# A change to a kernel

A Trainium2 kernel in raw Bass. Each change is traced through the code before it is run; then its result is given, and at the end why.

## The inputs

From the reference program:

~~~python
D_MODEL = 1024
BATCH = 1
SEQ = 256
DEPTH = 2
N_BRANCH = 4
ROPE_THETA = 500000.0
NORM_EPS = 1e-6
NEG_INF = -1e30
QBLOCK = 128
MAX_POS_OFFSET = 1024
A_GROUPS = 4
A_GROUP_DIM = 64
A_WIDTH = A_GROUPS * A_GROUP_DIM
A_CHUNK = 128
B_HEADS = 4
B_HEAD_DIM = 64
B_WIDTH = B_HEADS * B_HEAD_DIM
B_ROT_DIM = B_HEAD_DIM // 4
MOBA_BLOCK = 256
MOBA_TOPK = 3
MOBA_QCHUNK = 64
C_HEADS = 4
C_Q_RANK = 192
C_KV_RANK = 128
C_NOPE_DIM = 64
C_ROPE_DIM = 32
C_V_DIM = 64
C_QK_DIM = C_NOPE_DIM + C_ROPE_DIM
C_WIDTH = C_HEADS * C_V_DIM
D_WIDTH = 256
D_CONV = 31
FFN_DIM = 2816
N_EXPERTS = 8
TOP_K = 2
EXPERT_DIM = 1408
EXPERT_ROWS = 512
N_DENSE = (DEPTH + 1) // 2
N_MOE = DEPTH // 2
GATE_COLS = N_BRANCH * D_MODEL
A_COLS = 2 * A_WIDTH
B_COLS = 3 * B_WIDTH
C_COLS = C_Q_RANK + C_KV_RANK + C_ROPE_DIM
D_COLS = 2 * D_WIDTH
IN_COLS = GATE_COLS + A_COLS + B_COLS + C_COLS + D_COLS
kernel_name = 'hybrid_gated_gmlp_moba_mla_conv_moe_trunk'
~~~

The reference program's inputs, by name, type and shape:

~~~text
x: float32 [1, 256, 1024]
positions: int32 [1, 256]
attn_norm: float32 [2, 1024]
ffn_norm: float32 [2, 1024]
w_in: float32 [2, 1024, 6240]
a_ln_g: float32 [2, 256]
a_ln_b: float32 [2, 256]
a_ws: float32 [2, 4, 128, 128]
a_bs: float32 [2, 4, 128]
b_qn: float32 [2, 64]
b_kn: float32 [2, 64]
c_cq_norm: float32 [2, 192]
c_ckv_norm: float32 [2, 128]
c_w_uq: float32 [2, 192, 384]
c_w_ukv: float32 [2, 128, 512]
c_qn: float32 [2, 96]
c_kn: float32 [2, 96]
d_conv_w: float32 [2, 31, 256]
d_conv_b: float32 [2, 256]
d_ln_g: float32 [2, 256]
d_ln_b: float32 [2, 256]
w_branch: float32 [2, 4, 256, 1024]
w_out: float32 [2, 1024, 1024]
ffn_w_gate: float32 [1, 1024, 2816]
ffn_w_up: float32 [1, 1024, 2816]
ffn_w_down: float32 [1, 2816, 1024]
moe_router: float32 [1, 1024, 8]
moe_router_b: float32 [1, 8]
moe_w_gate: float32 [1, 8, 1024, 1408]
moe_w_up: float32 [1, 8, 1024, 1408]
moe_w_down: float32 [1, 8, 1408, 1024]
~~~

## The kernel

This version passes the check below. Parts that the changes do not touch are left out, as marked.

~~~python
from contextlib import ExitStack
import numpy as np
import concourse.bass as bass
from concourse import mybir
F32 = mybir.dt.float32
F32R = mybir.dt.float32r
I32 = mybir.dt.int32
U32 = mybir.dt.uint32
ALU = mybir.AluOpType
ACT = mybir.ActivationFunctionType
AX_X = mybir.AxisListType.X
P = 128
D = 1024
T = 256
MT = T // P
KD = D // P
DEPTH = 2
NB = 4
BW = 256
HEADS = 4
HD = 64
B_ROT = 16
CQ, CKV, CR = 192, 128, 32
C_QK = HD + CR
D_CONV = 31
FFN = 2816
NE = 8
EDIM = 1408
GATES = NB * D
# ... lines 30 to 39 left out
PIECE = 2048
HALF = PIECE // 2
RING = 3
ERING = 6
CHUNK_ORDER = [2, 3, 1, 4, 0]
WIDTHS = [min(512, REST - 512 * c) for c in range(5)]
MIX_PIECES = 33
FSTEP = 256
FSTEPS = FFN // FSTEP
FFN_BASE = MIX_PIECES
MOE_BASE = 2 * MIX_PIECES + 3 * FSTEPS
ESTEPS = [256] * 5 + [128]
PASS_PIECES = 18
SLOTS = 128
PASSES = 12
ORDER = [("g", 0), ("u", 0)]
# ... lines 56 to 61 stand in the diff
          'moe_w_gate', 'moe_w_up', 'moe_w_down']
N_PARAM = 17
def build_trunk(nc, a, out):
    with ExitStack() as ctx:
        base = (nc.sbuf_base + 63) // 64 * 64
        top = [base]
        def place(name, shape, dt=F32):
            n = 4 * int(np.prod(shape[1:]))
            t = nc.alloc_sbuf_tensor_at(name, shape, dt, offset=top[0])
            top[0] += (n + 31) // 32 * 32
            return t
        x = place("x", [P, MT, D])
        h = place("h", [P, MT * D])
        hTh = place("hTh", [P, KD, T], F32R)
        hTl = place("hTl", [P, KD, T], F32R)
# ... lines 77 to 79 left out
        gain = place("gain", [P, D])
        ident = place("ident", [P, P])
# ... lines 82 to 86 left out
        eps = place("eps", [P, 1])
        wr = place("wr", [P, KD, NE])
        rbias = place("rbias", [P, NE])
        wrh = place("wrh", [P, KD, NE], F32R)
        wrl = place("wrl", [P, KD, NE], F32R)
# ... lines 92 to 100 left out
        ssum = place("ssum", [P, MT])
        rstd = place("rstd", [P, 2, MT])
        stat = place("stat", [P, 64])
        shared = top[0]
        gates = place("gates", [P, MT, GATES])
# ... lines 106 to 109 left out
        oTh = place("oTh", [P, NB, 2, T], F32R)
        oTl = place("oTl", [P, NB, 2, T], F32R)
# ... lines 112 to 127 left out
        end = top[0]
        top[0] = shared
        sig = place("sig", [P, MT, FSTEP])
        act = place("act", [P, MT, FSTEP])
        aTh = [place(f"aTh{i}", [P, 2, T], F32R) for i in range(2)]
        aTl = [place(f"aTl{i}", [P, 2, T], F32R) for i in range(2)]
        ering = ring + [place(f"ring{i}", [P, PIECE]) for i in range(RING, ERING)]
        htokh = place("htokh", [P, MT, D], F32R)
        htokl = place("htokl", [P, MT, D], F32R)
        xgh = place("xgh", [P, KD, P], F32R)
        xgl = place("xgl", [P, KD, P], F32R)
# ... lines 139 to 142 left out
        pickT = place("pickT", [P, T], F32R)
# ... lines 144 to 149 stand in the diff
        wtop = place("wtop", [P, MT, 2])
# ... lines 151 to 158 left out
        eprod = place("eprod", [P, 3, NE])
        eidf = place("eidf", [P, PASSES])
# ... lines 161 to 167 stand in the diff
        probs = h[:, 0:HEADS * 384].rearrange("p (h k) -> p h k", h=HEADS)
# ... lines 169 to 172 left out
        bank = [ctx.enter_context(nc.psum_tensor(f"bank{i}", [P, 512], F32)) for i in range(8)]
        def sem(name):
            return ctx.enter_context(nc.semaphore(name))
        x_in = [sem(f"x_in{m}") for m in range(MT)]
        pos_in, iota_ready = sem("pos_in"), sem("iota_ready")
        out_done = sem("out_done")
        raw_in = [sem(f"raw_in{i}") for i in range(ERING)]
        hi_done, lo_done, w_used = sem("hi_done"), sem("lo_done"), sem("w_used")
        const_ready = sem("const_ready")
        pool_seq, dve_seq, act_seq = sem("pool_seq"), sem("dve_seq"), sem("act_seq")
        gain_in, gain_free = sem("gain_in"), sem("gain_free")
# ... lines 184 to 190 stand in the diff
        ang_ready, trig_ready = sem("ang_ready"), sem("trig_ready")
# ... lines 192 to 210 left out
        br_ev = sem("br_ev")
        zpad_ready = sem("zpad_ready")
        m0_done = sem("m0_done")
        yT_mm, yT_hi, yT_lo = sem("yT_mm"), sem("yT_hi"), sem("yT_lo")
        sig_ready, act_ready = sem("sig_ready"), sem("act_ready")
# ... lines 216 to 223 stand in the diff
        wslot_ready, diff_ready = sem("wslot_ready"), sem("diff_ready")
# ... lines 225 to 229 left out
        class Piece:
            def __init__(self, first, i=0, per_round=0, experts=False):
                self.number = first + per_round * i
                self.first = first
                if experts:
# ... lines 235 to 241 stand in the diff
                    self.slot = first % RING
                    self.landed = 16 * (per_round // RING) * i + 16 * (first // RING + 1)
                    self.raw = ring[self.slot]
                    self.depth = RING
            def part(self, hf):
                return (2 * self.first + hf) % 4
        def split_hi(eng, pc, n=HALF):
            eng.wait_ge(raw_in[pc.slot], pc.landed)
            for hf in range(2):
                if pc.first >= 2:
                    eng.wait_ge(w_used, 2 * pc.number + hf - 3)
                nc.scalar.copy(whi[pc.part(hf)][:, 0:n], pc.raw[:, hf * n:(hf + 1) * n]).then_inc(hi_done, 1)
        def split_lo(eng, pc, n=HALF):
            for hf in range(2):
                eng.wait_ge(hi_done, 2 * pc.number + hf + 1)
                q = pc.part(hf)
                nc.vector.tensor_tensor(wlo[q][:, 0:n], pc.raw[:, hf * n:(hf + 1) * n],
                                        whi[q][:, 0:n].bitcast(F32), ALU.subtract).then_inc(lo_done, 1)
        def w_half(eng, pc, hf, n, cols):
            eng.wait_ge(lo_done, 2 * pc.number + hf + 1)
            q = pc.part(hf)
            return (whi[q][:, 0:n].rearrange("p (k c) -> p k c", c=cols),
                    wlo[q][:, 0:n].rearrange("p (k c) -> p k c", c=cols))
        def mm3(o, sh, sl, wh, wl, start, stop):
            nc.tensor.matmul(o, sh, wh, start=start, stop=False)
            nc.tensor.matmul(o, sh, wl, start=False, stop=False)
            return nc.tensor.matmul(o, sl, wh, start=False, stop=stop)
        def mixer_pieces(l):
            b = (MIX_PIECES + 3 * FSTEPS) * l
            return [Piece(b + i) for i in range(MIX_PIECES)]
        def after_mixer(l, j):
            return Piece(FFN_BASE + j) if l == 0 else Piece(MOE_BASE + j, 0, PASS_PIECES, experts=True)
# ... lines 274 to 286 left out
        n_chunk = 13
        block = ctx.enter_context(nc.Block())
        @block.sync
        def _(sp):
            for m in range(MT):
                sp.dma_start(x[:, m, :], a['x'][0, P * m:P * (m + 1), :]).then_inc(x_in[m], 16)
# ... lines 293 to 300 stand in the diff
                for ci in range(n_chunk):
                    c0, n = chunk_cols(ci)
                    slots = chunk_pieces(ci)
                    kk = KD // len(slots)
# ... lines 305 to 311 stand in the diff
# ... lines 312 to 331 left out
            def expert_stream(p, e):
                sp.wait_ge(lo_done, 2 * MOE_BASE)
                for j, (kind, s) in enumerate(ORDER):
                    n = ESTEPS[s]
                    pc = Piece(MOE_BASE + j, p, PASS_PIECES, experts=True)
                    if j == RING:
                        sp.wait_ge(layer_done, 2)
# ... lines 339 to 344 stand in the diff
            with sp.Fori(0, NE - 1) as p:
                expert_stream(p, p)
            sp.wait_ge(tab_ready, 1)
# ... lines 348 to 417 left out
# ... lines 418 to 427 stand in the diff
                pe.wait_ge(param_in, 16 * N_PARAM * (l + 1))
                pe.wait_ge(hT_lo, 8 * l + 4)
# ... lines 430 to 539 left out
            def d_mean(l, src, ready, done, b):
                pe.wait_ge(ready, l + 1)
                for c in range(2):
# ... lines 543 to 559 stand in the diff
                        last.then_inc(m0_done, 1)
            def mixer(l):
# ... lines 562 to 579 left out
                def small(s):
# ... lines 581 to 606 left out
                    if s == 23:
# ... lines 608 to 638 stand in the diff
                        for m in range(MT):
                            t = slice(P * m, P * (m + 1))
                            for c in range(2):
                                last = mm3(bank[2 * m + c][:, :], hTh[:, k, t], hTl[:, k, t],
# ... lines 643 to 652 stand in the diff
                        for m in range(tiles):
                            t = slice(P * m, P * (m + 1))
                            last = mm3(out_bank(m)[:, col:col + n], st_h[:, k, t], st_l[:, k, t], wh[:, j, :],
# ... lines 656 to 667 stand in the diff
# ... lines 668 to 691 left out
                with pe.Fori(0, 3) as it:
                    for r in range(2):
                        body(2 * it + 3 + r, (3 + r) % 2, FFN_BASE + 8 + 3 * r, it, 6)
# ... lines 695 to 711 stand in the diff
# ... lines 712 to 714 left out
                nc.tensor.matmul(bank[6][:, 16:24], ones[:, :], mem[1], start=False, stop=True).then_inc(rank_mm, 1)
# ... lines 716 to 741 left out
            def expert_pass(p, before=None):
                first = before is None
                pe.wait_ge(gat_lo, 2 * p + 2)
                def down(s, pc):
# ... lines 746 to 749 left out
                    for hf in range(2):
                        wh, wl = w_half(pe, pc, hf, nk * D // 2, 512)
                        for c in range(nk):
                            k, cc = (hf, c) if nk == 2 else (0, hf)
# ... lines 754 to 759 stand in the diff
                        last = nc.tensor.transpose(bank[4][:, P * k:P * (k + 1)], act[:, 0, P * k:P * (k + 1)],
                                                   ident[:, :])
                    last.then_inc(e_aT_mm, 1)
                for j, (kind, s) in enumerate(ORDER):
# ... lines 764 to 766 left out
                    if kind == "d":
# ... lines 768 to 770 left out
# ... lines 771 to 777 stand in the diff
# ... lines 778 to 798 left out
        def _(act_e):
            own = [0]
            def link(ins):
# ... lines 802 to 825 stand in the diff
# ... lines 826 to 838 left out
            def gate_sigmoid(l, n):
                act_e.wait_ge(prj_ev, n_chunk * l + 5 + 2 * (n + 1))
                for m in range(MT):
                    g = gates[:, m, D * n:D * (n + 1)]
                    nc.scalar.activation(g, g, ACT.Sigmoid).then_inc(gate_sig, 1)
            def mixer(l):
                pcs = mixer_pieces(l)
                last_of = {chunk_pieces(ci)[-1]: ci for ci in range(n_chunk)}
# ... lines 847 to 861 stand in the diff
                        act_e.wait_ge(cms, l + 1)
                        nc.scalar.activation(stat[:, 16:18], stat[:, 16:18], ACT.Sqrt, bias=eps[:, 0:1], scale=1.0 / CQ)
                        nc.scalar.activation(stat[:, 18:20], stat[:, 18:20], ACT.Sqrt, bias=eps[:, 0:1],
                                             scale=1.0 / CKV).then_inc(cms_root, 1)
# ... lines 866 to 917 left out
                    if s == 24:
                        act_e.wait_ge(dvar_mm, l + 1)
                        nc.scalar.activation(dsd, bank[5][:, 0:T], ACT.Sqrt, bias=eps[:, 0:1]).then_inc(dms_root, 1)
                        act_e.wait_ge(dlin_ready, l + 1)
                        nc.scalar.activation(zpad[:, :, 0:T], dxc[:, :, :], ACT.Sigmoid).then_inc(dsig_ready, 1)
                        gate_sigmoid(l, 2)
                    if s == 25:
# ... lines 925 to 942 stand in the diff
                                   bank[6 + par][:, :].rearrange("p (k t) -> p k t", t=T)).then_inc(aT_hi, 1)
                def body(i, par, first, it, per, ahead=True):
# ... lines 945 to 948 left out
# ... lines 949 to 954 stand in the diff
                with act_e.Fori(0, 4) as it:
                    for r in range(2):
# ... lines 957 to 963 stand in the diff
# ... lines 964 to 998 left out
            def rows_upper(q):
                act_e.wait_ge(w_used, 2 * (MOE_BASE + PASS_PIECES) + 2 * PASS_PIECES * q)
                act_e.wait_ge(wslot_ready, q + 1)
                for c in range(2):
# ... lines 1003 to 1024 stand in the diff
            expert_pass(0)
            act_e.wait_ge(tab_ready, 1)
# ... lines 1027 to 1031 left out
        def _(dve):
            own = [0]
            def link(ins):
                own[0] += 1
# ... lines 1036 to 1061 stand in the diff
                c2 = float(np.float32(np.round((two_pi - c1) * 2 ** 21) / 2 ** 21))
# ... lines 1063 to 1251 left out
            def d_finish(l):
# ... lines 1253 to 1259 left out
                dve.wait_ge(dsig_ready, l + 1)
# ... lines 1261 to 1300 stand in the diff
# ... lines 1301 to 1343 left out
                    if s == 26:
# ... lines 1345 to 1367 stand in the diff
                                    aTh[par][:, :, :].bitcast(F32), ALU.subtract).then_inc(aT_lo, 1)
                def body(i, par, first, it, per, ahead=True):
# ... lines 1370 to 1372 left out
                    if ahead:
                        split_lo(dve, Piece(first + 3, it, per))
                    turned(i, par)
                gated(0)
                split_lo(dve, Piece(FFN_BASE + 2))
                turned(0, 0)
# ... lines 1379 to 1381 left out
                body(9, 1, FFN_BASE + 26, 0, 0)
# ... lines 1383 to 1390 stand in the diff
                V.memset(tab[:, :, :], 0.0)
# ... lines 1392 to 1404 stand in the diff
# ... lines 1405 to 1412 left out
                for s in range(2):
                    for m in range(MT):
# ... lines 1415 to 1420 stand in the diff
# ... lines 1421 to 1505 left out
            def rows_lower(q):
                for c in range(2):
                    dve.wait_ge(y_hi, 2 * q + c + 1)
                    o = slice(512 * c, 512 * (c + 1))
                    V.scalar_tensor_tensor(out=yl[:, o], in0=bank[c][:, :], scalar=wslot[:, 0:1],
                                           in1=yh[:, o].bitcast(F32), op0=ALU.mult, op1=ALU.subtract).then_inc(y_lo, 1)
            def scattered(q, m):
                for c in range(2):
# ... lines 1514 to 1533 stand in the diff
            expert_pass(0)
            dve.wait_ge(tab_ready, 1)
# ... lines 1536 to 1554 left out
~~~

## The check

Each version is built for the chip and then run in the instruction-level simulator with its race detector on. The run must end, and the outputs must be finite and agree with the reference within bounds. A version can fail by a data race, a semaphore race, a deadlock, NaN or inf, wrong values, a read of memory that it has not written, or a refusal by the build. The simulator fills memory that was never written with NaN and refuses most reads of bytes that still belong to an earlier tile. The race detector takes semaphore waits and drains, with what follows from them, as order. Queue order serves between TensorE's matmuls and transposes, except in the row-tile case below; on another engine it does not order a compute instruction's write after an earlier compute instruction's read, whatever the distance. It also counts as data races, when nothing orders them, two engines on one PSUM bank and 32-partition quadrant, reads included; two matmuls from different row tiles of one tiling mode into one bank and quadrant; and two Pool instructions in which different Q7 cores both read or both write the same 16 partitions, the cores being counted from each operand's start partition. A wait on an engine's compute instruction covers its earlier compute instructions. Most reads of SBUF or PSUM bytes last written under another tensor's name are refused, padding included.

## Change 1, to the kernel above

~~~diff
--- before.py
+++ after.py
@@ -56,6 +56,7 @@
 for _s in range(1, 6):
     ORDER += [("g", _s), ("u", _s), ("d", _s - 1)]
 ORDER += [("d", 5)]
+PAIRED = [j for j, (_k, _s) in enumerate(ORDER) if _s == 5 and _k != "d"]
 INPUTS = ['x', 'positions', 'attn_norm', 'ffn_norm', 'w_in', 'a_ln_g', 'a_ln_b', 'a_ws', 'a_bs', 'b_qn', 'b_kn',
           'c_cq_norm', 'c_ckv_norm', 'c_w_uq', 'c_w_ukv', 'c_qn', 'c_kn', 'd_conv_w', 'd_conv_b', 'd_ln_g',
           'd_ln_b', 'w_branch', 'w_out', 'ffn_w_gate', 'ffn_w_up', 'ffn_w_down', 'moe_router', 'moe_router_b',
@@ -144,6 +145,7 @@
         wcol = place("wcol", [P, MT])
         wslot = place("wslot", [P, 1])
         lg = place("lg", [P, MT, NE])
+        lgT = place("lgT", [P, T])
         top8 = place("top8", [P, MT, 8])
         idx8 = place("idx8", [P, MT, 8], U32)
         idxf = place("idxf", [P, MT, 2])
@@ -161,7 +163,9 @@
         eidi = place("eidi", [P, PASSES], I32)
         lastf = place("lastf", [P, 1])
         lasti = place("lasti", [P, 1], I32)
+        squares = place("squares", [P, MT, D])
         top[0] = max(end, top[0])
+        print("mixer end", end, "moe end", top[0], "base", shared)
         assert top[0] <= nc.sbuf_usable_end, (top[0], nc.sbuf_usable_end)
         hm = h[:, :].rearrange("p (m d) -> p m d", m=MT)
         scr0, scr1 = h[:, 0:D], h[:, D:2 * D]
@@ -184,7 +188,7 @@
         param_in = sem("param_in")
         layer_done = sem("layer_done")
         x_new = sem("x_new")
-        rms_sum, rms_root, h_ready = sem("rms_sum"), sem("rms_root"), sem("h_ready")
+        rms_root, rstd_ready, h_ready = sem("rms_root"), sem("rstd_ready"), sem("h_ready")
         hT_mm, hT_hi, hT_lo = sem("hT_mm"), sem("hT_hi"), sem("hT_lo")
         prj_ev = sem("prj_ev")
         wprep_mm, wprep_ev = sem("wprep_mm"), sem("wprep_ev")
@@ -216,8 +220,8 @@
         aT_mm, aT_hi, aT_lo = sem("aT_mm"), sem("aT_hi"), sem("aT_lo")
         router_in, tok_hi, tok_lo, wr_hi, wr_lo = (sem("router_in"), sem("tok_hi"), sem("tok_lo"), sem("wr_hi"),
                                                    sem("wr_lo"))
-        lg_mm, top_ready, wtop_ready, member_ready, rank_mm, tab_ready = (
-            sem("lg_mm"), sem("top_ready"), sem("wtop_ready"), sem("member_ready"), sem("rank_mm"),
+        lg_mm, lgT_ev, lgT_mm, wtop_ready, member_ready, rank_mm, tab_ready = (
+            sem("lg_mm"), sem("lgT_ev"), sem("lgT_mm"), sem("wtop_ready"), sem("member_ready"), sem("rank_mm"),
             sem("tab_ready"))
         e_sig, e_act = sem("e_sig"), sem("e_act")
         silu_ready, e_silu = sem("silu_ready"), sem("e_silu")
@@ -235,7 +239,10 @@
                     j = first - MOE_BASE
                     self.slot = j % ERING
                     before = MOE_BASE // RING if self.slot < RING else 0
-                    self.landed = 16 * (per_round // ERING) * i + 16 * (before + j // ERING + 1)
+                    paired = [q for q in PAIRED if q % ERING == self.slot]
+                    extra = 1 if paired and j >= paired[0] else 0
+                    self.landed = (16 * (PASS_PIECES // ERING + len(paired)) * i
+                                   + 16 * (before + j // ERING + 1 + extra))
                     self.raw = ering[self.slot]
                     self.depth = ERING
                 else:
@@ -293,8 +300,10 @@
             def fetch(pc, src, k, cols):
                 if pc.first >= pc.depth:
                     sp.wait_ge(lo_done, 2 * pc.number - 2 * pc.depth + 2)
-                sp.dma_start(pc.raw[:, 0:k * cols].rearrange("p (k c) -> p k c", c=cols),
-                             src).then_inc(raw_in[pc.slot], 16)
+                dst = pc.raw[:, 0:k * cols].rearrange("p (k c) -> p k c", c=cols)
+                if len(src.shape) == 4:
+                    dst = pc.raw[:, 0:k * cols].rearrange("p (h k c) -> p h k c", h=2, c=cols)
+                sp.dma_start(dst, src).then_inc(raw_in[pc.slot], 16)
             def mixer_stream(l):
                 pcs = mixer_pieces(l)
                 w = a['w_in'][l].rearrange("(k p) n -> p k n", p=P)
@@ -305,7 +314,7 @@
                     for j, s in enumerate(slots):
                         fetch(pcs[s], w[:, kk * j:kk * (j + 1), c0:c0 + n], kk, n)
                 for n in range(NB):
-                    fetch(pcs[25 + n], a['w_branch'][l, n].rearrange("(k p) n -> p k n", p=P), 2, D)
+                    fetch(pcs[25 + n], a['w_branch'][l, n].rearrange("(k p) (c n) -> p c k n", p=P, n=512), 4, 512)
                 wo = a['w_out'][l].rearrange("(k p) n -> p k n", p=P)
                 for j in range(4):
                     fetch(pcs[29 + j], wo[:, 2 * j:2 * j + 2, :], 2, D)
@@ -339,6 +348,13 @@
                     if kind == "d":
                         src = ed[bass.ds(e, 1), :, 2 * s:2 * s + n // P, :].rearrange("e p k n -> (e p) k n")
                         fetch(pc, src, n // P, D)
+                    elif s == 5:
+                        sp.wait_ge(lo_done, 2 * pc.number - 2 * pc.depth + 2)
+                        k0 = 0 if kind == "g" else KD // 2
+                        for i, w in enumerate((eg, eu)):
+                            src = w[bass.ds(e, 1), :, k0:k0 + KD // 2, 256 * s:256 * s + n]
+                            sp.dma_start(pc.raw[:, 0:KD * n].rearrange("p (k c) -> p k c", c=2 * n)[:, :, n * i:n * i + n],
+                                         src.rearrange("e p k n -> (e p) k n")).then_inc(raw_in[pc.slot], 16)
                     else:
                         w = eg if kind == "g" else eu
                         fetch(pc, w[bass.ds(e, 1), :, :, 256 * s:256 * s + n].rearrange("e p k n -> (e p) k n"), KD, n)
@@ -418,10 +434,10 @@
         def _(pe):
             def transposed_h(k):
                 for m in range(MT):
-                    pe.wait_ge(h_ready, 2 * k + m + 1)
                     for g in range(2):
+                        pe.wait_ge(h_ready, 4 * k + 2 * m + g + 1)
                         for j in range(4):
-                            last = nc.tensor.transpose(bank[4 + 2 * m + g][:, P * j:P * (j + 1)],
+                            last = nc.tensor.transpose(bank[4 + m + 2 * g][:, P * j:P * (j + 1)],
                                                        hm[:, m, P * (4 * g + j):P * (4 * g + j + 1)], ident[:, :])
                         last.then_inc(hT_mm, 1)
             def prep(l):
@@ -543,17 +559,15 @@
                     last = nc.tensor.matmul(bank[b][:, 0:T], mean_w[:, :], src[:, c, :], start=(c == 0),
                                             stop=(c == 1))
                 last.then_inc(done, 1)
-            def tile_by_tile(pc, b0, tokens, start, bank_read=None):
+            def tile_by_tile(pc, tokens):
                 w = [w_half(pe, pc, hf, HALF, D) for hf in range(2)]
                 for m in range(MT):
                     for c in range(2):
-                        if bank_read is not None:
-                            bank_read(m, c)
                         for hf in range(2):
                             sh, sl = tokens(m, hf)
                             o = slice(512 * c, 512 * (c + 1))
-                            last = mm3(bank[b0 + 2 * m + c][:, :], sh, sl, w[hf][0][:, 0, o], w[hf][1][:, 0, o],
-                                       start and hf == 0, hf == 1)
+                            last = mm3(bank[2 * m + c][:, :], sh, sl, w[hf][0][:, 0, o], w[hf][1][:, 0, o], False,
+                                       hf == 1)
                             if m == 1 and c == 1:
                                 last.then_inc(w_used, 1)
                     if m == 0:
@@ -608,31 +622,40 @@
                         d_mean(l, dacc, conv_ready, dmean_mm, 7)
                     if s == 24:
                         d_mean(l, zpad[:, :, 0:T], dsq_ready, dvar_mm, 5)
-                pe.wait_ge(hT_lo, 8 * l + 4)
                 for ci in range(n_chunk):
                     for s in chunk_pieces(ci):
+                        if s < 2:
+                            pe.wait_ge(hT_lo, 8 * l + 2 * s + 2)
                         proj_piece(ci, s)
                         small(s)
                 for n in range(NB):
-                    pc = pcs[25 + n]
                     pe.wait_ge(o_lo[n], l + 1)
+                    if n == 0:
+                        pe.wait_ge(prj_ev, n_chunk * (l + 1))
                     if n == 1:
                         pe.wait_ge(dms_root, l + 1)
-                    if n == 0:
-                        pe.wait_ge(prj_ev, n_chunk * (l + 1))
-                    tile_by_tile(pc, 4 * (n % 2), lambda m, hf: (oTh[:, n, hf, P * m:P * (m + 1)],
-                                                                 oTl[:, n, hf, P * m:P * (m + 1)]), True,
-                                 (lambda m, c: pe.wait_ge(br_ev, 4 * (NB * l + n - 2) + 2 * m + c + 1))
-                                 if n >= 2 else None)
-                for m in range(MT):
-                    for g in range(2):
-                        pe.wait_ge(br_ev, 4 * (NB * l + 3) + 2 * m + g + 1)
+                    for c in range(2):
+                        if n >= 2:
+                            pe.wait_ge(br_ev, 4 * (NB * l + n - 2) + 2 * c + 2)
+                        wh, wl = w_half(pe, pcs[25 + n], c, HALF, 512)
+                        for m in range(MT):
+                            t = slice(P * m, P * (m + 1))
+                            for k in range(2):
+                                last = mm3(bank[4 * (n % 2) + 2 * c + m][:, :], oTh[:, n, k, t], oTl[:, n, k, t],
+                                           wh[:, k, :], wl[:, k, :], k == 0, k == 1)
+                        last.then_inc(w_used, 1)
+                def merged_T(g):
+                    for m in range(MT):
+                        pe.wait_ge(br_ev, 4 * (NB * l + 3) + 2 * g + m + 1)
                         for j in range(4):
-                            last = nc.tensor.transpose(bank[4 + 2 * m + g][:, P * j:P * (j + 1)],
+                            last = nc.tensor.transpose(bank[4 + 2 * g + m][:, P * j:P * (j + 1)],
                                                        hm[:, m, P * (4 * g + j):P * (4 * g + j + 1)], ident[:, :])
                         last.then_inc(yT_mm, 1)
-                pe.wait_ge(yT_lo, 4 * (l + 1))
+                merged_T(0)
+                pe.wait_ge(yT_lo, 4 * l + 2)
                 for j in range(3):
+                    if j == 2:
+                        pe.wait_ge(yT_lo, 4 * l + 4)
                     for hf in range(2):
                         wh, wl = w_half(pe, pcs[29 + j], hf, HALF, D)
                         k = 2 * j + hf
@@ -643,10 +666,14 @@
                                            wh[:, 0, 512 * c:512 * (c + 1)], wl[:, 0, 512 * c:512 * (c + 1)],
                                            k == 0, k == KD - 1)
                         last.then_inc(w_used, 1)
-                tile_by_tile(pcs[32], 0, lambda m, hf: (hTh[:, 6 + hf, P * m:P * (m + 1)],
-                                                        hTl[:, 6 + hf, P * m:P * (m + 1)]), False)
-            def gate_up(pc, col, n, out_bank, st_h, st_l, tiles):
+                    if j == 0:
+                        merged_T(1)
+                tile_by_tile(pcs[32], lambda m, hf: (hTh[:, 6 + hf, P * m:P * (m + 1)],
+                                                     hTl[:, 6 + hf, P * m:P * (m + 1)]))
+            def gate_up(pc, col, n, out_bank, st_h, st_l, tiles, first=False):
                 for hf in range(2):
+                    if first:
+                        pe.wait_ge(hT_lo, 4 + 2 * hf + 2)
                     wh, wl = w_half(pe, pc, hf, 4 * n, n)
                     for j in range(4):
                         k = 4 * hf + j
@@ -656,12 +683,11 @@
                                        wl[:, j, :], k == 0, k == KD - 1)
                     last.then_inc(w_used, 1)
             def ffn():
-                pe.wait_ge(hT_lo, 8)
                 gu = lambda m: bank[4 + m]
                 def step_gu(i, pg, pu, first=False):
                     if not first:
                         pe.wait_ge(act_ready, i)
-                    gate_up(pg, 0, FSTEP, gu, hTh, hTl, MT)
+                    gate_up(pg, 0, FSTEP, gu, hTh, hTl, MT, first)
                     gate_up(pu, FSTEP, FSTEP, gu, hTh, hTl, MT)
                 def step_T(i, par):
                     pe.wait_ge(act_ready, i + 1)
@@ -695,17 +721,22 @@
                 for i in (9, 10):
                     body(i, i % 2, FFN_BASE + 2 + 3 * (i - 1), 0, 0)
                 pe.wait_ge(aT_lo, 11)
-                tile_by_tile(Piece(FFN_BASE + 32), 0, lambda m, hf: (aTh[0][:, hf, P * m:P * (m + 1)],
-                                                                     aTl[0][:, hf, P * m:P * (m + 1)]), False)
+                tile_by_tile(Piece(FFN_BASE + 32), lambda m, hf: (aTh[0][:, hf, P * m:P * (m + 1)],
+                                                                  aTl[0][:, hf, P * m:P * (m + 1)]))
             def router():
                 pe.wait_ge(hT_lo, 16)
                 pe.wait_ge(wr_lo, 1)
-                for m in range(MT):
-                    t = slice(P * m, P * (m + 1))
-                    for k in range(KD):
-                        last = mm3(bank[7][:, 8 * m:8 * m + 8], hTh[:, k, t], hTl[:, k, t], wrh[:, k, :], wrl[:, k, :],
-                                   k == 0, k == KD - 1)
+                o = bank[7][0:NE, 0:T]
+                for k in range(KD):
+                    nc.tensor.matmul(o, wrh[:, k, :], hTh[:, k, :], start=(k == 0), stop=False)
+                    nc.tensor.matmul(o, wrh[:, k, :], hTl[:, k, :], start=False, stop=False)
+                    last = nc.tensor.matmul(o, wrl[:, k, :], hTh[:, k, :], start=False, stop=(k == KD - 1))
                 last.then_inc(lg_mm, 1)
+                pe.wait_ge(lgT_ev, 1)
+                for m in range(MT):
+                    last = nc.tensor.transpose(bank[6][:, 32 + 8 * m:40 + 8 * m], lgT[0:NE, P * m:P * (m + 1)],
+                                               ident[0:NE, 0:NE])
+                last.then_inc(lgT_mm, 1)
                 pe.wait_ge(member_ready, 1)
                 mem = [tab[:, 2 + m, 0:NE] for m in range(MT)]
                 nc.tensor.matmul(bank[6][:, 0:8], upstrict[:, :], mem[0], start=True, stop=True)
@@ -754,6 +785,14 @@
                             last = mm3(bank[cc][:, :], aTh[s % 2][:, k, 0:P], aTl[s % 2][:, k, 0:P], wh[:, c, :],
                                        wl[:, c, :], s == 0 and k == 0, s == 5)
                         last.then_inc(w_used, 1)
+                def paired_gate_up(pc, k0, n, out_bank):
+                    for hf in range(2):
+                        wh, wl = w_half(pe, pc, hf, 4 * n, 2 * n)
+                        for j in range(2):
+                            k = k0 + 2 * hf + j
+                            last = mm3(out_bank[:, 0:2 * n], xgh[:, k, :], xgl[:, k, :], wh[:, j, :], wl[:, j, :],
+                                       k == 0, k == KD - 1)
+                        last.then_inc(w_used, 1)
                 def turn(s):
                     pe.wait_ge(e_act, 6 * p + s + 1)
                     for k in range(ESTEPS[s] // P):
@@ -771,7 +810,10 @@
                         if s == 4:
                             gather(p + 1, (1,))
                         continue
-                    gate_up(pc, 0 if kind == "g" else n, n, gu, xgh, xgl, 1)
+                    if s == 5:
+                        paired_gate_up(pc, 0 if kind == "g" else KD // 2, n, gu(0))
+                    else:
+                        gate_up(pc, 0 if kind == "g" else n, n, gu, xgh, xgl, 1)
                     if kind == "u" and s == 0:
                         if not first:
                             scatter(before)
@@ -802,24 +844,33 @@
                 own[0] += 1
                 ins.then_inc(act_seq, 1)
                 act_e.wait_ge(act_seq, own[0])
-            def token_norm(k):
-                nc.scalar.activation(stat[:, 62:63], eps[:, 0:1], ACT.Sqrt)
-                for m in range(MT):
-                    if k == 0:
-                        act_e.wait_ge(x_in[m], 16)
-                    else:
-                        act_e.wait_ge(x_new, 4 * (k - 1) + 2 * m + 2)
-                    link(nc.scalar.activation(hm[:, m, :], x[:, m, :], ACT.Square, accum_out=ssum[:, m:m + 1]))
-                    nc.scalar.activation(rstd[:, 0, m:m + 1], ssum[:, m:m + 1], ACT.Sqrt, bias=eps[:, 0:1],
-                                         scale=1.0 / D).then_inc(rms_root, 1)
-                if k:
-                    norm_upper(k)
-            def norm_upper(k):
-                for m in range(MT):
-                    for g in range(2):
-                        act_e.wait_ge(hT_mm, 4 * k + 2 * m + g + 1)
-                        nc.scalar.copy(hTh[:, 4 * g:4 * g + 4, P * m:P * (m + 1)],
-                                       bank[4 + 2 * m + g][:, :].rearrange("p (k t) -> p k t", t=P)).then_inc(hT_hi, 1)
+            def square_sum(k, m):
+                idle = gates[:, 1, (2 + m) * D:(3 + m) * D] if k < 3 else squares[:, m, :]
+                return nc.scalar.activation(idle, x[:, m, :], ACT.Square, accum_out=ssum[:, m:m + 1])
+            def norm_upper(k, m):
+                for g in range(2):
+                    act_e.wait_ge(hT_mm, 4 * k + 2 * m + g + 1)
+                    nc.scalar.copy(hTh[:, 4 * g:4 * g + 4, P * m:P * (m + 1)],
+                                   bank[4 + m + 2 * g][:, :].rearrange("p (k t) -> p k t", t=P)).then_inc(hT_hi, 1)
+            def token_norm(k, piece=None):
+                if k == 0:
+                    norm_upper(k, 0)
+                    norm_upper(k, 1)
+                    split_hi(act_e, Piece(0))
+                    split_hi(act_e, Piece(1))
+                    link(square_sum(k, 0))
+                else:
+                    act_e.wait_ge(x_new, 4 * (k - 1) + 2)
+                    square_sum(k, 0)
+                    norm_upper(k, 0)
+                    norm_upper(k, 1)
+                if 0 < k < 3:
+                    split_hi(act_e, piece)
+                link(square_sum(k, 1))
+                nc.scalar.activation(rstd[:, 0, :], ssum[:, :], ACT.Sqrt, bias=eps[:, 0:1],
+                                     scale=1.0 / D).then_inc(rms_root, 1)
+                if k == 3:
+                    split_hi(act_e, piece)
             def attention_exp(l, which):
                 act_e.wait_ge(mx_ready, 2 * l + which + 1)
                 for m in range(MT):
@@ -847,15 +898,24 @@
                 def chunk_ev(ci):
                     c0, n = chunk_cols(ci)
                     act_e.wait_ge(w_used, 2 * pcs[chunk_pieces(ci)[-1]].number + 2)
+                    if ci == 0:
+                        act_e.wait_ge(rstd_ready, 2 * l + 1)
                     for m in range(MT):
                         dst = prj[:, m, c0 - GATES:c0 - GATES + n] if ci < 5 else gates[:, m, c0:c0 + n]
-                        last = nc.scalar.copy(dst, bank[2 * (ci % 2) + m][:, 0:n])
+                        last = nc.scalar.mul(dst, bank[2 * (ci % 2) + m][:, 0:n], rstd[:, 1, m:m + 1])
                     last.then_inc(prj_ev, 1)
+                def merged_upper(g):
+                    for m in range(MT):
+                        act_e.wait_ge(yT_mm, 4 * l + 2 * g + m + 1)
+                        nc.scalar.copy(hTh[:, 4 * g:4 * g + 4, P * m:P * (m + 1)],
+                                       bank[4 + 2 * g + m][:, :].rearrange("p (k t) -> p k t", t=P)).then_inc(yT_hi, 1)
                 for s in range(MIX_PIECES):
+                    if s == 28:
+                        merged_upper(0)
                     if s + 2 < MIX_PIECES:
                         split_hi(act_e, pcs[s + 2], piece_half(s + 2))
-                    else:
-                        split_hi(act_e, after_mixer(l, s + 2 - MIX_PIECES))
+                    elif s + 2 == MIX_PIECES:
+                        split_hi(act_e, after_mixer(l, 0))
                     if s in last_of:
                         chunk_ev(last_of[s])
                     if s == 3:
@@ -925,18 +985,14 @@
                         act_e.wait_ge(do_ready, l + 1)
                         nc.scalar.copy(oTh[:, 3, :, :], dacc[:, :, :]).then_inc(o_hi[3], 1)
                         gate_sigmoid(l, 3)
-                    if s == 28:
-                        for m in range(MT):
-                            for g in range(2):
-                                act_e.wait_ge(yT_mm, 4 * l + 2 * m + g + 1)
-                                nc.scalar.copy(hTh[:, 4 * g:4 * g + 4, P * m:P * (m + 1)],
-                                               bank[4 + 2 * m + g][:, :].rearrange("p (k t) -> p k t", t=P)
-                                               ).then_inc(yT_hi, 1)
+                    if s == 29:
+                        merged_upper(1)
             def ffn():
                 def sigmoid(i, pu):
                     act_e.wait_ge(w_used, 2 * pu.number + 2)
                     for m in range(MT):
-                        nc.scalar.activation(sig[:, m, :], bank[4 + m][:, 0:FSTEP], ACT.Sigmoid).then_inc(sig_ready, 1)
+                        nc.scalar.activation(sig[:, m, :], bank[4 + m][:, 0:FSTEP], ACT.Sigmoid,
+                                             scale=rstd[:, 1, m:m + 1]).then_inc(sig_ready, 1)
                 def turned(i, par):
                     act_e.wait_ge(aT_mm, i + 1)
                     nc.scalar.copy(aTh[par][:, :, :],
@@ -949,6 +1005,7 @@
                     if ahead:
                         split_hi(act_e, Piece(first + 3, it, per))
                     turned(i, par)
+                act_e.wait_ge(rstd_ready, 2)
                 sigmoid(0, Piece(FFN_BASE + 1))
                 split_hi(act_e, Piece(FFN_BASE + 2))
                 turned(0, 0)
@@ -957,7 +1014,7 @@
                         body(2 * it + 1 + r, (1 + r) % 2, FFN_BASE + 2 + 3 * r, it, 6)
                 body(9, 1, FFN_BASE + 26, 0, 0)
                 body(10, 0, FFN_BASE + 29, 0, 0, ahead=False)
-                for j in range(3):
+                for j in range(2):
                     split_hi(act_e, Piece(FFN_BASE + 32 + j))
             def expert_pass(p, before=None):
                 first = before is None
@@ -1003,22 +1060,22 @@
                     nc.scalar.mul(yh[:, 512 * c:512 * (c + 1)], bank[c][:, :], wslot[:, 0:1]).then_inc(y_hi, 1)
             act_e.wait_ge(const_ready, 1)
             token_norm(0)
-            split_hi(act_e, Piece(0))
-            split_hi(act_e, Piece(1))
-            norm_upper(0)
             act_e.wait_ge(ang_ready, 2)
             nc.scalar.activation(sinT[:, :, :], sinT[:, :, :], ACT.Sin)
             nc.scalar.activation(cosT[:, :, :], cosT[:, :, :], ACT.Sin).then_inc(trig_ready, 1)
             mixer(0)
-            token_norm(1)
+            token_norm(1, after_mixer(0, 1))
             act_e.wait_ge(router_in, 32)
             nc.scalar.copy(wrh[:, :, :], wr[:, :, :]).then_inc(wr_hi, 1)
             ffn()
-            token_norm(2)
+            token_norm(2, Piece(FFN_BASE + 34))
             mixer(1)
-            token_norm(3)
+            token_norm(3, after_mixer(1, 1))
+            act_e.wait_ge(lg_mm, 1)
+            nc.scalar.copy(lgT[0:NE, :], bank[7][0:NE, 0:T]).then_inc(lgT_ev, 1)
+            act_e.wait_ge(rstd_ready, 4)
             for m in range(MT):
-                nc.scalar.copy(htokh[:, m, :], hm[:, m, :]).then_inc(tok_hi, 1)
+                nc.scalar.mul(htokh[:, m, :], hm[:, m, :], rstd[:, 1, m:m + 1]).then_inc(tok_hi, 1)
             act_e.wait_ge(diff_ready, 1)
             nc.scalar.activation(wtop[:, :, :], diff[:, :, :], ACT.Sigmoid).then_inc(wtop_ready, 1)
             gathered_upper(0)
@@ -1036,26 +1093,41 @@
                 ins.then_inc(dve_seq, 1)
                 dve.wait_ge(dve_seq, own[0])
             V = nc.vector
-            def lower_hT(k, done, hi, first):
-                for m in range(MT):
-                    for g in range(2):
-                        dve.wait_ge(hi, first + 2 * m + g + 1)
+            def lower_hT(done, hi, count, halves=(0, 1)):
+                for g in halves:
+                    for m in range(MT):
+                        dve.wait_ge(hi, count(m, g))
                         o = slice(P * m, P * (m + 1))
                         V.tensor_tensor(hTl[:, 4 * g:4 * g + 4, o],
-                                        bank[4 + 2 * m + g][:, :].rearrange("p (k t) -> p k t", t=P),
+                                        bank[4 + m + 2 * g][:, :].rearrange("p (k t) -> p k t", t=P),
                                         hTh[:, 4 * g:4 * g + 4, o].bitcast(F32), ALU.subtract).then_inc(done, 1)
-            def token_norm(k):
+            def token_norm(k, last_piece=None, stage=0, piece=None):
                 dve.wait_ge(gain_in, 16 * (k + 1))
                 for m in range(MT):
-                    dve.wait_ge(rms_root, 2 * k + m + 1)
-                    link(V.reciprocal(rstd[:, 1, m:m + 1], rstd[:, 0, m:m + 1]))
-                    V.scalar_tensor_tensor(out=hm[:, m, :], in0=x[:, m, :], scalar=rstd[:, 1, m:m + 1], in1=gain[:, :],
-                                           op0=ALU.mult, op1=ALU.mult).then_inc(h_ready, 1)
+                    if k == 0:
+                        dve.wait_ge(x_in[m], 16)
+                    elif m == 0:
+                        dve.wait_ge(m0_done, stage)
+                    else:
+                        dve.wait_ge(w_used, 2 * last_piece.number + 2)
+                    for c in range(2):
+                        cols = slice(512 * c, 512 * (c + 1))
+                        o = x[:, m, cols]
+                        if k:
+                            V.tensor_tensor(o, o, bank[2 * m + c][:, :], ALU.add).then_inc(x_new, 1)
+                            dve.wait_ge(x_new, 4 * (k - 1) + 2 * m + c + 1)
+                        V.tensor_tensor(hm[:, m, cols], o, gain[:, cols], ALU.mult).then_inc(h_ready, 1)
                 V.engine_nop().then_inc(gain_free, 2)
-                if k:
-                    norm_lower(k)
-            def norm_lower(k):
-                lower_hT(k, hT_lo, hT_hi, 4 * k)
+                lower_hT(hT_lo, hT_hi, lambda m, g: 4 * k + 2 * m + g + 1)
+                if k == 0:
+                    split_lo(dve, Piece(0))
+                    split_lo(dve, Piece(1))
+                elif k < 3:
+                    split_lo(dve, piece)
+                dve.wait_ge(rms_root, k + 1)
+                V.reciprocal(rstd[:, 1, :], rstd[:, 0, :]).then_inc(rstd_ready, 1)
+                if k == 3:
+                    split_lo(dve, piece)
             def angles():
                 two_pi = 2 * np.pi
                 c1 = 6.28125
@@ -1261,40 +1333,29 @@
                 V.tensor_tensor(dacc[:, :, :], dxc[:, :, :], zpad[:, :, 0:T], ALU.mult).then_inc(do_ready, 1)
             def merge(l, n, pc):
                 dve.wait_ge(gate_sig, 2 * (NB * l + n + 1))
-                for m in range(MT):
-                    if m == 0:
-                        dve.wait_ge(m0_done, 6 * l + n + 1)
-                    else:
-                        dve.wait_ge(w_used, 2 * pc.number + 2)
-                    for c in range(2):
+                for c in range(2):
+                    dve.wait_ge(w_used, 2 * pc.number + c + 1)
+                    for m in range(MT):
                         g = gates[:, m, D * n + 512 * c:D * n + 512 * (c + 1)]
                         y = hm[:, m, 512 * c:512 * (c + 1)]
-                        b = bank[4 * (n % 2) + 2 * m + c][:, :]
+                        b = bank[4 * (n % 2) + 2 * c + m][:, :]
                         if n == 0:
                             V.tensor_tensor(y, g, b, ALU.mult).then_inc(br_ev, 1)
                         else:
                             link(V.tensor_tensor(g, g, b, ALU.mult))
                             V.tensor_tensor(y, y, g, ALU.add).then_inc(br_ev, 1)
-            def add_to_x(pc, stage):
-                for m in range(MT):
-                    if m == 0:
-                        dve.wait_ge(m0_done, stage)
-                    else:
-                        dve.wait_ge(w_used, 2 * pc.number + 2)
-                    for c in range(2):
-                        o = x[:, m, 512 * c:512 * (c + 1)]
-                        V.tensor_tensor(o, o, bank[2 * m + c][:, :], ALU.add).then_inc(x_new, 1)
             def mixer(l):
                 pcs = mixer_pieces(l)
                 taps = {13: (0, 6), 14: (6, 4), 15: (10, 4), 16: (14, 6), 17: (20, 6), 18: (26, 8), 19: (34, 8),
                         20: (42, 8), 21: (50, 8), 22: (58, 4)}
                 for s in range(MIX_PIECES):
-                    if s == MIX_PIECES - 1:
-                        add_to_x(pcs[s], 6 * l + 5)
+                    if s == 28:
+                        merge(l, 3, pcs[s])
+                        lower_hT(yT_lo, yT_hi, lambda m, g: 4 * l + 2 * g + m + 1, (0,))
                     if s + 2 < MIX_PIECES:
                         split_lo(dve, pcs[s + 2], piece_half(s + 2))
-                    else:
-                        split_lo(dve, after_mixer(l, s + 2 - MIX_PIECES))
+                    elif s + 2 == MIX_PIECES:
+                        split_lo(dve, after_mixer(l, 0))
                     if s == 2:
                         prep(l)
                     if s == 3:
@@ -1345,23 +1406,33 @@
                         dve.wait_ge(o_hi[3], l + 1)
                         V.tensor_tensor(oTl[:, 3, :, :], dacc[:, :, :], oTh[:, 3, :, :].bitcast(F32),
                                         ALU.subtract).then_inc(o_lo[3], 1)
-                    if 25 <= s < 29:
+                    if 25 <= s < 28:
                         merge(l, s - 25, pcs[s])
-                    if s == 28:
-                        lower_hT(l, yT_lo, yT_hi, 4 * l)
+                    if s == 29:
+                        lower_hT(yT_lo, yT_hi, lambda m, g: 4 * l + 2 * g + m + 1, (1,))
                 V.engine_nop().then_inc(layer_done, 1)
-            def swiglu(m, b, n, e_done, e_count, out_sem):
+            def swiglu(m, b, n, e_done, e_count, out_sem, scaled=False):
                 s = sig[:, m, 0:n]
-                V.tensor_tensor(s, s, b[:, 0:n], ALU.mult).then_inc(e_done, 1)
+                r = rstd[:, 1, m:m + 1]
+                if scaled:
+                    V.scalar_tensor_tensor(out=s, in0=b[:, 0:n], scalar=r, in1=s, op0=ALU.mult,
+                                           op1=ALU.mult).then_inc(e_done, 1)
+                else:
+                    V.tensor_tensor(s, s, b[:, 0:n], ALU.mult).then_inc(e_done, 1)
                 dve.wait_ge(e_done, e_count)
-                ins = V.tensor_tensor(act[:, m, 0:n], s, b[:, n:2 * n], ALU.mult)
+                if scaled:
+                    ins = V.scalar_tensor_tensor(out=act[:, m, 0:n], in0=b[:, n:2 * n], scalar=r, in1=s, op0=ALU.mult,
+                                                 op1=ALU.mult)
+                else:
+                    ins = V.tensor_tensor(act[:, m, 0:n], s, b[:, n:2 * n], ALU.mult)
                 if out_sem is not None:
                     ins.then_inc(out_sem, 1)
             def ffn():
                 def gated(i):
                     for m in range(MT):
                         dve.wait_ge(sig_ready, 2 * i + m + 1)
-                        swiglu(m, bank[4 + m], FSTEP, silu_ready, 2 * i + m + 1, act_ready if m else None)
+                        swiglu(m, bank[4 + m], FSTEP, silu_ready, 2 * i + m + 1,
+                               act_ready if m else None, scaled=True)
                 def turned(i, par):
                     dve.wait_ge(aT_hi, i + 1)
                     V.tensor_tensor(aTl[par][:, :, :], bank[6 + par][:, :].rearrange("p (k t) -> p k t", t=T),
@@ -1383,8 +1454,6 @@
                 body(10, 0, FFN_BASE + 29, 0, 0, ahead=False)
                 split_lo(dve, Piece(FFN_BASE + 32))
                 split_lo(dve, Piece(FFN_BASE + 33))
-                add_to_x(Piece(FFN_BASE + 32), 6)
-                split_lo(dve, Piece(FFN_BASE + 34))
             def router_prep():
                 dve.wait_ge(iota_ready, 1)
                 V.tensor_copy(iotaf[:, :], iotai[:, :])
@@ -1392,13 +1461,11 @@
                 dve.wait_ge(wr_hi, 1)
                 V.tensor_tensor(wrl[:, :, :], wr[:, :, :], wrh[:, :, :].bitcast(F32), ALU.subtract).then_inc(wr_lo, 1)
             def router():
-                for m in range(MT):
-                    dve.wait_ge(tok_hi, m + 1)
-                    V.tensor_tensor(htokl[:, m, :], hm[:, m, :], htokh[:, m, :].bitcast(F32),
-                                    ALU.subtract).then_inc(tok_lo, 1)
-                dve.wait_ge(lg_mm, 1)
-                link(V.tensor_tensor(lg[:, :, :], bank[7][:, 0:16].rearrange("p (m e) -> p m e", m=MT),
-                                     rbias[:, :].unsqueeze(1).to_broadcast([P, MT, NE]), ALU.add))
+                dve.wait_ge(lgT_mm, 1)
+                for m in range(MT):
+                    last = V.scalar_tensor_tensor(out=lg[:, m, :], in0=bank[6][:, 32 + 8 * m:40 + 8 * m],
+                                                  scalar=rstd[:, 1, m:m + 1], in1=rbias[:, :], op0=ALU.mult, op1=ALU.add)
+                link(last)
                 for m in range(MT):
                     last = V.max(top8[:, m, :], lg[:, m, :])
                 link(last)
@@ -1415,6 +1482,11 @@
                         last = V.tensor_scalar(hot[:, s, m, :], iotaf[:, 0:NE], idxf[:, m, s:s + 1], None, ALU.is_equal)
                 link(last)
                 V.tensor_tensor(tab[:, 2:4, 0:NE], hot[:, 0, :, :], hot[:, 1, :, :], ALU.add).then_inc(member_ready, 1)
+                for m in range(MT):
+                    dve.wait_ge(tok_hi, m + 1)
+                    V.scalar_tensor_tensor(out=htokl[:, m, :], in0=hm[:, m, :], scalar=rstd[:, 1, m:m + 1],
+                                           in1=htokh[:, m, :].bitcast(F32), op0=ALU.mult,
+                                           op1=ALU.subtract).then_inc(tok_lo, 1)
                 dve.wait_ge(member_ready, 1)
                 dve.wait_ge(wtop_ready, 1)
                 for m in range(MT):
@@ -1514,20 +1586,17 @@
                     dve.wait_ge(sca_mm, 4 * q + 2 * m + c + 1)
                     o = x[:, m, 512 * c:512 * (c + 1)]
                     V.tensor_tensor(o, o, bank[(0, 5)[m] + c][:, :], ALU.add).then_inc(sca_add, 1)
+            token_norm(0)
             dve.wait_ge(const_ready, 1)
             dve.wait_ge(pos_in, 16)
             angles()
-            token_norm(0)
-            split_lo(dve, Piece(0))
-            split_lo(dve, Piece(1))
-            norm_lower(0)
             mixer(0)
-            token_norm(1)
+            token_norm(1, Piece(MIX_PIECES - 1), 1, after_mixer(0, 1))
             router_prep()
             ffn()
-            token_norm(2)
+            token_norm(2, Piece(FFN_BASE + 32), 2, Piece(FFN_BASE + 34))
             mixer(1)
-            token_norm(3)
+            token_norm(3, mixer_pieces(1)[-1], 3, after_mixer(1, 1))
             router()
             pick_slots(0)
             gathered_lower(0)
~~~

### Trace

1. Hunks in order.
 - `PAIRED`, `Piece.landed`: counts on `raw_in` for expert pieces 14 and 15.
 - `lgT` (1 KiB), `squares` (8 KiB) placed in the MoE overlay; `print`.
 - Semaphores: `rms_sum`, `top_ready` go; `rstd_ready`, `lgT_ev`, `lgT_mm` come.
 - `fetch`, `w_branch`: column-major halves of [k, 512]. `expert_stream`: two DMAs per paired piece.
 - PE: transposes into `bank[4 + m + 2 * g]`, branches by column half, `merged_T`, split `hT_lo` waits, router with tokens as columns, `paired_gate_up`.
 - ACT: `token_norm` squares into `gates`/`squares`, `chunk_ev` scales by `rstd`, `merged_upper`, sigmoid with `scale`.
 - DVE: `token_norm` now adds to x and multiplies only by gain; reciprocal comes later; `merge` by c; scaled `swiglu`; router reads bank 6.

2. Paired counts. `ORDER` gives g5 = 14, u5 = 15, so slots 2 and 3. Slot 2 holds j = 2, 8, 14: 1 + 1 + 2 DMAs, 64 a round. j = 14, round 0: 16*(33 + 2 + 1 + 1) = 592 = 528 + 64. Slot 3 has `before` 0: j = 15 gives 64. Both DMAs must land to meet the value. Destination: 8*128 = 1024 floats as 4 x 256; half 0 is 512 floats, two k rows. PE reads k = k0 + 2*hf + j, cols 256, gate at 0..127 and up at 128..255, start only at k = 0. The layout agrees with the old one.

3. Branch pieces. Half c of the raw piece holds [k=2, 512], and `w_half(..., HALF, 512)` reads that. The DMA source is written with four dimensions (p, c, k, n); the Trainium skill describes 4-D operand layouts and gives no refusal here, so a small build risk remains. PE writes bank 4*(n%2)+2c+m. For n = 2, c = 0 it waits br_ev 4*NB*l + 2, exactly the two merges of n = 0, c = 0. `merge` waits `w_used` 2*number+c+1, raised after both m. Consistent.

4. `merged_T`. g = 0 waits br_ev 4*(NB*l+3)+1 and +2: banks 4 and 5 have been read and columns 0..511 finished. ACT counts yT_mm 4l+2g+m+1, DVE counts yT_hi likewise. PE takes k = 0..3 after yT_lo 4l+2, and k = 4, 5 after 4l+4. Could the loops lock? ACT s = 28 needs merge 3, which DVE runs first at s = 28, needing piece 28, split at s = 26. PE's piece 29 was split at s = 27; `merged_T(1)` follows it, and ACT and DVE serve it at s = 29. No cycle.

5. `m0_done` is now raised once per `tile_by_tile`: 1 after mixer 0, 2 after ffn, 3 after mixer 1. The calls pass 1, 2, 3. x_new reaches 4(k-1)+2m+c+1, h_ready 4k+2m+c+1. PE waits those of h_ready. DVE waits on itself through x_new between the add and the gain product.

6. hT_lo. DVE lowers g outermost, so 2 of 4 means g = 0 for both m. Piece 0 covers k = 0..3, waiting 8l+2; piece 1 waits 8l+4. FFN half 0 waits 6, half 1 waits 8. Banks 4 and 5 belong to g = 0, so FFN's first write to them misses DVE's reads of 6 and 7.

7. Squares in `gates[:, 1, 2048:4096]` lie 24 to 32 KiB into the overlay; `sig` to `aTl` end at 12 KiB, and FFN uses only rings 0 to 2. For k = 3 expert DMAs may already fill rings 3 to 5, hence `squares`. `layer_done` 2 now comes before the x update, but merge 3 has by then consumed every gate. Space: growth is 9 KiB of overlay, and the total cannot be formed since lines 106 to 109 and 112 to 127 are left out.

8. Does ACT read x at k = 0 unsynchronised? It passes `hT_mm` for both m, which follows PE, `h_ready` and DVE's `x_in[m]`. Ordered. Does PE read `ident` too early, now that DVE waits `const_ready` after `token_norm(0)`? PE's start lies in lines left out; no finding.

9. Router operands. `bank[7][0:NE, 0:T]` is one bank, 256 columns. ACT copies to `lgT[0:NE, :]`; PE transposes those eight rows with `ident[0:NE, 0:NE]` into bank 6, columns 32 to 47. PE touches bank 6 again only after `member_ready`. Legal and ordered.

10. Who orders the new readers of `rstd[:, 1, :]`? The old line was `link(V.reciprocal(...))`, a self-wait. The new one is `V.reciprocal(rstd[:, 1, :], rstd[:, 0, :]).then_inc(rstd_ready, 1)` with no DVE wait.
 - k = 0 and 2: the reader is ACT's `chunk_ev`, after `rstd_ready` 2l+1 = 1, 3. Ordered.
 - k = 1: ACT waits 2; DVE's `swiglu` waits `sig_ready`, raised after that ACT wait. Ordered.
 - k = 3, ACT: `htokh` after `rstd_ready` 4. Ordered.
 - k = 3, DVE: `dve.wait_ge(lgT_mm, 1)`, then `scalar_tensor_tensor(out=lg..., scalar=rstd[:, 1, m:m + 1], ...)`.

11. Following `lgT_mm` back: PE's transposes follow `lgT_ev`, which is ACT's copy after `lg_mm`. That copy stands before `act_e.wait_ge(rstd_ready, 4)`. `lg_mm` follows hT_lo 16 and wr_lo 1; the sixteenth hT_lo is the last lowering, before the reciprocal, and wr_lo dates from layer 0. ACT's `split_hi(piece)` for piece 100 waits raw_in and w_used 197, 198, met by earlier DMAs and PE. DVE's own `split_lo` waits `hi_done` 201, 202, which ACT raises after `rms_root`, not after `rstd_ready`. No wait in the chain is on the reciprocal or a later DVE instruction. The first `link` of `router` comes after both reads.

12. Could queue order close it? Two subtractions stand between write and read, and the Trainium skill's VectorE page measured stale per-partition scalars only for consecutive operations, with one intervening operation removing the effect. So the value would very likely be right. The same page says DRAIN does not make a same-engine read after a write safe, and the check takes waits and drains as order. By that rule this pair is unordered. Whether the detector excuses a distant read after a write on one engine is the only doubt.

13. Remaining places. `htokl` reads `rstd` after several links. Overwrites of `rstd` at k = 2 and 3 follow `rms_root`, behind `h_ready`, behind the old DVE reads. `swiglu` has one PSUM input. Arithmetic: sigmoid(r·g)·(r·g)·(r·u), r·logits + bias, hm·r for tokens: all match the normalised form.

14. Weighing: values and counts agree, and no deadlock shows. The fault met on every schedule is the k = 3 router reading `rstd[:, 1, m]` on VectorE with no wait behind its reciprocal. The 4-D DMA and the unseen PE start rank below. The forecast is a data race on `rstd`, with some chance that the detector accepts the pair.

Verdict before the run: it fails with a data race (chance of passing: 40 in 100).

### Result

The version failed with a data race.

~~~text
RaceCondition: Single-core race (core 0)
READ(rstd_86) without proper synchronization with prior op WRITE(rstd_86) which is DVE instruction #715, but this READ is only synchronized with DVE instructions through #714.
Prior Instruction I-7862 : DVE Reciprocal wait:S[rms_root]>=4 out=[dt.float32@rstd_86_set+2:[[4, 128], [1, 2]]] in=[dt.float32@rstd_86_set:[[4, 128], [1, 2]]]  update:S[rstd_ready]++1
Current Instruction I-7868 : DVE TensorScalarPtr wait:S[lgT_mm]>=1 out=[dt.float32@lg_131_set:[[16, 128], [1, 8]]] in=[dt.float32@bank6_set+32:[[512, 128], [1, 8]], dt.float32@rstd_86_set+2:[[4, 128], [1, 1]], dt.float32@rbias_73_set:[[8, 128], [1, 8]]] op0=AluOpType.mult reverse0=False op1=AluOpType.add reverse1=False apply_transpose=False is_tensor_scalar_addr=False is_scalar_tensor_tensor=True is_tensor_tensor_scan=False negate_second_output=False 
~~~

## Trying a fix

Step 10 found this fault: write I-7862 (DVE #715, the reciprocal) and read I-7868, whose wait on lgT_mm gives order only through #714. The router needs a wait for rstd_ready 4 before that read; it also covers htokl. Step 10's other readers are ordered.

~~~diff
--- before.py
+++ after.py
@@ -1463,4 +1463,5 @@
             def router():
                 dve.wait_ge(lgT_mm, 1)
+                dve.wait_ge(rstd_ready, 4)
                 for m in range(MT):
                     last = V.scalar_tensor_tensor(out=lg[:, m, :], in0=bank[6][:, 32 + 8 * m:40 + 8 * m],
~~~

The fourth reciprocal raises rstd_ready to 4 and stands before the router on VectorE, so the wait is always met and orders both scaled logit operations after it. No count or space changes. The risk is a second fault behind the first: the paired expert pieces, the token split and the expert loop come later in the program. Their printed counts and layouts agree, so a pass is likely. Chance of passing: 85 in 100.

The patched version passed the check.

The run confirms that the reader now has order behind the reciprocal and that no further fault stood behind the race in the simulator; the patched version was not run on a chip. The wait cures the fault and gives up no part of the change. It sits on VectorE's own earlier instruction, so it cannot lock. The `swiglu` readers need no mending, since `sig_ready` follows ACT's wait for `rstd_ready` 2.

## Why change 1 failed

The rule comes from the message: a read must be synchronised with the write, even when both are on VectorE and other instructions stand between. Before the change, the self-wait in `link(V.reciprocal(...))` protected every later VectorE reader.

The Trainium skill's VectorE page agrees that DRAIN does not make such a read safe, but it also measured that one intervening VectorE operation removes the stale value. Harm on a chip is therefore unclear (not run).

The trace in hindsight. Steps 10 and 11 decided it, and they hold: they followed the reader's wait back to the lowering just before the reciprocal. Recounted: 592 and 64 on `raw_in`, 197 and 198 on `w_used`, 201 and 202 on `hi_done`, 16 on `hT_lo`. The result settles step 12's doubt: the detector does not excuse the read despite the two subtractions between. Steps 3 and 8 left the 4-D DMA and the start of PE open, the latter on left-out lines. The patched version keeps those lines and passes, so the build accepts the DMA and the simulator finds no fault in either; neither was run on a chip.

To carry over. When a self-waited write on VectorE is moved and its wait turned into a semaphore for other engines, trace every later VectorE reader's wait back and check that it reaches the write itself, not the instruction before it.
